# A change to a kernel

A Trainium2 kernel in raw Bass. Each change is traced through the code before it is run; then its result is given, and at the end why.

## The inputs

From the reference program:

~~~python
D_MODEL = 1024
BATCH = 1
SEQ = 2048
DEPTH = 1
N_HEADS = 8
N_KV_HEADS = 2
HEAD_DIM = 64
GROUP = N_HEADS // N_KV_HEADS
ATTN_WIDTH = N_HEADS * HEAD_DIM
KV_WIDTH = N_KV_HEADS * HEAD_DIM
WINDOW = 128
BLOCK = 128
SSM_WIDTH = D_MODEL // 2
SSM_CH = 16
SSM_GROUPS = SSM_WIDTH // SSM_CH
SSM_STATE = 64
DT_MIN = 1e-3
DT_MAX = 1e-1
D_FF = 2816
CONV_WIDTH = 3
N_BRANCH = 2
IN_WIDTH = ATTN_WIDTH + 2 * KV_WIDTH + SSM_WIDTH + N_BRANCH * D_MODEL
EPS = 1e-6
NEG_INF = -1e30
kernel_name = "hybrid_gqa_s5_convffn_encoder"
~~~

The reference program's inputs, by name, type and shape:

~~~text
x: float32 [1, 2048, 1024]
norm_mix_pre: float32 [1, 1024]
w_in: float32 [1, 1024, 3328]
attn_sink: float32 [1, 8]
lam_re_f: float32 [1, 32, 64]
lam_im_f: float32 [1, 32, 64]
log_dt_f: float32 [1, 32]
b_re_f: float32 [1, 32, 64, 16]
b_im_f: float32 [1, 32, 64, 16]
c_re_f: float32 [1, 32, 16, 64]
c_im_f: float32 [1, 32, 16, 64]
lam_re_b: float32 [1, 32, 64]
lam_im_b: float32 [1, 32, 64]
log_dt_b: float32 [1, 32]
b_re_b: float32 [1, 32, 64, 16]
b_im_b: float32 [1, 32, 64, 16]
c_re_b: float32 [1, 32, 16, 64]
c_im_b: float32 [1, 32, 16, 64]
ssm_d: float32 [1, 512]
w_glu: float32 [1, 512, 512]
b_glu: float32 [1, 512]
w_branch_attn: float32 [1, 512, 1024]
w_branch_ssm: float32 [1, 512, 1024]
w_out: float32 [1, 1024, 1024]
norm_mix_post: float32 [1, 1024]
norm_ffn_pre: float32 [1, 1024]
w_ffn_gate: float32 [1, 1024, 2816]
w_ffn_up: float32 [1, 1024, 2816]
conv_w: float32 [1, 3, 2816]
conv_b: float32 [1, 2816]
w_ffn_down: float32 [1, 2816, 1024]
norm_ffn_post: float32 [1, 1024]
~~~

## The kernel

This version passes the check below. Parts that the changes do not touch are left out, as marked.

~~~python
import math
from contextlib import ExitStack
import concourse.bass as bass
import concourse.mybir as mybir
F32 = mybir.dt.float32
F32R = mybir.dt.float32r
BF16 = mybir.dt.bfloat16
I32 = mybir.dt.int32
ALU = mybir.AluOpType
ACT = mybir.ActivationFunctionType
AX_X = mybir.AxisListType.X
P = 128
TOK = 2048
# ... lines 14 to 19 left out
SSM, SSM_CH, SSM_N = 512, 16, 64
GROUPS = SSM // SSM_CH
# ... lines 22 to 25 left out
BANK = 512
# ... lines 27 to 29 left out
SSM_L = 8
SSM_J = TOK // SSM_L
# ... lines 32 to 46 left out
    def sem(self, name):
        self.handles.append(self.nc.alloc_semaphore(f"{self.tag}_{name}", self.lowest + len(self.handles)))
        return self.handles[-1]
    def pool_dma_sem(self, name):
        return self.nc.alloc_semaphore(f"{self.tag}_{name}", max(self.nc.free_semaphores))
def carve(region, shapes):
    views, used = {}, 0
    for name, (partitions, sizes) in shapes.items():
        axes = "abcde"[:len(sizes)]
        views[name] = region[0:partitions, used:used + math.prod(sizes)].rearrange(
# ... lines 57 to 62 left out
def over_tiles(engine, step, ahead=None, after_first=None):
# ... lines 64 to 84 left out
class NormTranspose:
# ... lines 86 to 140 left out
    def scalar(self, act, psum):
# ... lines 142 to 148 left out
        def keep_hi(i, s):
            t = i * RING + s
            act.wait_ge(self.turned, t + 3)
            act.activation(self.feat_hi[:, :, bass.ds(t * P, P)], psum[:, s % 2, :, :], ACT.Copy)\
# ... lines 153 to 175 left out
    def tensor(self, pe, psum, banks, ws):
# ... lines 177 to 183 left out
        def quarter(i, s):
            cols = bass.ds(i * BANK, BANK)
            for k in range(s * KD // RING, (s + 1) * KD // RING):
                last = split_products(pe, banks[:, bass.ds(i, 1), :], ws.hi[:, 0, k], ws.lo[:, 0, k],
# ... lines 188 to 236 left out
def stage_project_in(nc, x, gain, w_in, qkv, u_scratch, gate_scratch, bases):
    with ExitStack() as ctx:
# ... lines 239 to 243 left out
        banks = m.psum("banks", [P, 8, BANK])
        turn_psum = banks[:, 4:8, :].rearrange("p (s b) (k t) -> p s (b k) t", s=2, t=P)
# ... lines 246 to 259 left out
        def _(sync):
            nt.load(sync, ws, [(s, w_in, slice(s * P, (s + 1) * P)) for s in range(2)])
# ... lines 262 to 274 left out
        def _(pe):
            def product(i, s):
                b = i * 2 + s
                pe.wait_ge(ws.lo_ready, b + 1)
                for c in range(CHUNKS):
                    pe.wait_ge(chunk_free, b * CHUNKS + c + 1)
                    for k in range(KD):
                        cols = slice(c * BANK, (c + 1) * BANK)
                        last = split_products(pe, banks[:, s * CHUNKS + c, :], ws.hi[:, s, k], ws.lo[:, s, k],
# ... lines 284 to 286 left out
            nt.tensor(pe, turn_psum, banks, ws)
# ... lines 288 to 292 left out
        def _(act):
# ... lines 294 to 297 left out
            for first, count, dest, kind in parts:
                dest_rows = dest.rearrange("(b p) t -> b p t", p=P)
                with act.Fori(0, count // 2) as i:
                    for s in range(2):
# ... lines 302 to 304 left out
                        for c in range(CHUNKS):
                            ws.wait_chunk(act, b + first, c)
                            if kind == "by chunk":
                                out = rows_out[:, s, :].rearrange("p (l j) -> p j l", l=SSM_L)
                                n = BANK // SSM_L
                                out = out[:, c * n:(c + 1) * n, :]
                                src = banks[:, s * CHUNKS + c, :].rearrange("p (j l) -> p j l", l=SSM_L)
                            else:
                                out = rows_out[:, s, c * BANK:(c + 1) * BANK]
                                src = banks[:, s * CHUNKS + c, :]
                            func = ACT.Sigmoid if kind == "sigmoid" else ACT.Copy
# ... lines 316 to 320 left out
def stage_gate_up(nc, x_mid, gain, w_gate, w_up, conv_w, conv_b, f_scratch):
    with ExitStack() as ctx:
# ... lines 323 to 328 left out
        banks = m.psum("banks", [P, 8, BANK])
        turn_psum = banks[:, 4:8, :].rearrange("p (s b) (k t) -> p s (b k) t", s=2, t=P)
# ... lines 331 to 347 left out
        def _(sync):
            nt.load(sync, ws, [(s, weights, slice(0, P)) for s, weights in enumerate((w_gate, w_up))])
# ... lines 350 to 353 left out
        def _(pe):
            def product(i, s):
                pe.wait_ge(ws.lo_ready, i * 2 + s + 1)
                for c in range(CHUNKS):
                    pe.wait_ge(up_read if s else gate_read, i * CHUNKS + c + 1)
                    for k in range(KD):
                        cols = slice(c * BANK, (c + 1) * BANK)
                        last = split_products(pe, banks[:, s * CHUNKS + c, :], ws.hi[:, s, k], ws.lo[:, s, k],
# ... lines 362 to 364 left out
            nt.tensor(pe, turn_psum, banks, ws)
# ... lines 366 to 370 left out
        def _(act):
# ... lines 372 to 379 left out
            with act.Fori(0, KF) as i:
                act.wait_ge(gate_free, i + 1)
                for c in range(CHUNKS):
                    ws.wait_chunk(act, i * 2, c)
                    act.activation(gate[:, 1 + c * BANK:1 + (c + 1) * BANK], banks[:, c, :], ACT.Copy)\
# ... lines 385 to 388 left out
        def _(dve):
# ... lines 390 to 406 left out
            def times_up(i):
                dve.wait_ge(gelu_done, i + 2)
                for c in range(CHUNKS):
                    cols = slice(c * BANK, (c + 1) * BANK)
                    ws.wait_chunk(dve, i * 2 + 1, c)
                    dve.tensor_tensor(conv[:, cols], conv[:, cols], banks[:, CHUNKS + c, :], ALU.mult)\
# ... lines 413 to 493 left out
def stage_down(nc, f_scratch, w_down, gain, x_mid, out):
    with ExitStack() as ctx:
        m = Pool(nc, ctx, "dn")
        pn = PostNorm(m, x_mid, gain, out)
        KH = KF // 2
# ... lines 499 to 522 left out
        def _(sync):
            def load_tile(half, t):
                for h in range(2):
                    sync.wait_ge(f_lo_ready, t * 2 + (half * TILES * 2 + h + 1))
# ... lines 527 to 551 left out
        def _(pe):
            def tile(i, s, half, first=False, last=False):
                n = i * 2 + (half * TILES + s)
                pe.wait_ge(y_free, n + 1)
                for k in range(KF):
                    if k % KH == 0:
                        pe.wait_ge(f_lo_ready, n * 2 + (k // KH + 3))
                    if first and k % 2 == 0:
                        pe.wait_ge(w_lo_ready, half * PAIRS + k // 2 + 1)
                    done = split_products(pe, y[:, s], f_hi[:, s, k], f_lo[:, s, k],
                                          w_hi[:, k], w_lo[:, k], k == 0, k == KF - 1)
                    if last and k % 2 and k < KF - 1:
                        done.then_inc(w_used, 1)
                done.then_inc(y_done, 1)
            for half in range(2):
                tile(0, 0, half, first=True)
                tile(0, 1, half)
                with pe.Fori(1, TILES // 2 - 1) as i:
                    for s in range(2):
                        tile(i, s, half)
                tile(TILES // 2 - 1, 0, half)
                tile(TILES // 2 - 1, 1, half, last=half == 0)
        @block.scalar
        def _(act):
            def split_hi(i, s, halves=range(2)):
                n = i * 2 + s
                for h in halves:
                    act.wait_ge(y_done, n + 1)
                    act.wait_ge(f_in[h], n * 16 + 16)
                    act.activation(f_hi[:, s, h * KH:(h + 1) * KH], f_raw[:, h], ACT.Copy)\
                        .then_inc(f_hi_ready, 1)
            def split_weights_hi(half, pairs):
                for a in pairs:
                    g = half * PAIRS + a
                    act.wait_ge(w_in[g % RAW], g // RAW * 16 + 16)
                    if half and a < PAIRS - 1:
                        act.wait_ge(w_used, a + 1)
                    elif half:
                        act.wait_ge(y_done, TILES + 2)
                    act.activation(w_hi[:, 2 * a:2 * a + 2], w_raw[:, g % RAW], ACT.Copy).then_inc(w_hi_ready, 1)
# ... lines 592 to 614 left out
        def _(dve):
            def split_lo(i, s, halves=range(2)):
                n = i * 2 + s
                for h in halves:
                    dve.wait_ge(f_hi_ready, n * 2 + h + 1)
                    part = slice(h * KH, (h + 1) * KH)
                    dve.tensor_tensor(f_lo[:, s, part], f_raw[:, h], f_hi[:, s, part].bitcast(F32),
                                      ALU.subtract).then_inc(f_lo_ready, 1)
            def split_weights_lo(half, pairs):
                for a in pairs:
                    g = half * PAIRS + a
# ... lines 626 to 661 left out
def stage_branches(nc, attn_scratch, y_scratch, gate_scratch, w_glu, b_glu, w_attn, w_ssm, merged_scratch):
    with ExitStack() as ctx:
# ... lines 664 to 673 left out
        banks = m.psum("banks", [P, 8, BANK])
# ... lines 675 to 694 left out
        def _(sync):
            with nc.allow_non_contiguous_dma(reason="512 bias values"):
                sync.dma_start(bias[:], b_glu.rearrange("(k p) -> p k", p=P)).then_inc(bias_in, 16)
            ws.load(sync, w_glu, 0, 0, 0, slice(0, P))
            for c in range(CHUNKS):
                cols = slice(c * BANK, (c + 1) * BANK)
                sync.dma_start(y[:, :, cols], y_scratch.rearrange("(k p) t -> p k t", p=P)[:, :, cols])\
                    .then_inc(y_in[c], 16)
            ws.load(sync, w_glu, 1, 0, 1, slice(P, 2 * P))
# ... lines 704 to 720 left out
        def _(pe):
            ws.start(pe)
            def product(b, s, x_hi, x_lo, first=False):
                pe.wait_ge(ws.lo_ready, b + 1)
                for c in range(CHUNKS):
# ... lines 726 to 728 left out
                    for k in range(K):
                        cols = slice(c * BANK, (c + 1) * BANK)
                        last = split_products(pe, banks[:, s * CHUNKS + c, :], ws.hi[:, s, k], ws.lo[:, s, k],
# ... lines 732 to 746 left out
        def _(act):
            act.wait_ge(bias_in, 16)
            for c in range(CHUNKS):
                cols = slice(c * BANK, (c + 1) * BANK)
                act.wait_ge(y_in[c], 16)
                act.activation(y_hi[:, :, cols], y[:, :, cols], ACT.Copy).then_inc(hi_ready, 1)
            for k in range(K):
                act.wait_ge(rows_in[k], 16)
                act.activation(attn_hi[:, k], rows[:, k], ACT.Copy).then_inc(hi_ready, 1)
            for b in range(K):
                for c in range(CHUNKS):
                    ws.wait_chunk(act, b, c)
                    bank = banks[:, b % 2 * CHUNKS + c, :]
                    act.activation(bank, bank, ACT.Sigmoid, bias=bias[:, b:b + 1]).then_inc(sigmoid_ready, 1)
            for k in range(K):
                act.wait_ge(glu_done, K * CHUNKS)
                act.activation(y_hi[:, k].rearrange(by_token, l=SSM_L), y[:, k].rearrange(by_chunk, l=SSM_L),
                               ACT.Copy).then_inc(hi_ready, 1)
# ... lines 765 to 772 left out
        def _(dve):
# ... lines 774 to 777 left out
            for c in range(CHUNKS):
                cols = slice(c * BANK, (c + 1) * BANK)
# ... lines 780 to 787 left out
            for b in range(K):
                for c in range(CHUNKS):
                    dve.wait_ge(sigmoid_ready, b * CHUNKS + c + 1)
                    cols = slice(c * BANK, (c + 1) * BANK)
                    dve.tensor_tensor(y[:, b, cols], y[:, b, cols], banks[:, b % 2 * CHUNKS + c, :], ALU.mult)\
# ... lines 793 to 796 left out
            for k in range(K):
                dve.wait_ge(hi_ready, CHUNKS + K + k + 1)
                dve.tensor_tensor(y_lo[:, k].rearrange(by_token, l=SSM_L), y[:, k].rearrange(by_chunk, l=SSM_L),
                                  y_hi[:, k].bitcast(F32).rearrange(by_token, l=SSM_L), ALU.subtract)\
                    .then_inc(lo_ready, 1)
            def merge(i, s, last=False):
                n = i * 2 + s
                for h in range(2):
                    dve.wait_ge(gates_in[s][h], i * 16 + 16)
                    for c in range(CHUNKS):
                        ws.wait_chunk(dve, n * 2 + (K + h), c)
                        cols = slice(c * BANK, (c + 1) * BANK)
                        dve.tensor_tensor(rows[:, 2 * s + h, cols], rows[:, 2 * s + h, cols],
                                          banks[:, h * CHUNKS + c, :], ALU.mult).then_inc(gated, 1)
# ... lines 811 to 821 left out
def stage_out(nc, merged_scratch, w_out, gain, x, x_mid):
    with ExitStack() as ctx:
# ... lines 824 to 865 left out
        def _(pe):
            def tile(i, s, first=False):
# ... lines 868 to 870 left out
                for k in range(KD):
                    if first:
                        pe.wait_ge(w_lo_ready, k + 1)
                    for h in range(2):
                        cols = slice(h * BANK, (h + 1) * BANK)
                        done = split_products(pe, y[:, s, h], g_hi[:, s, k], g_lo[:, s, k],
                                              w_hi[:, k, cols], w_lo[:, k, cols], k == 0, k == KD - 1)
                done.then_inc(y_done, 1)
# ... lines 879 to 885 left out
        def _(act):
            def split_hi(i, s):
                act.wait_ge(y_done, i * 2 + s + 1)
                act.wait_ge(g_in[s], i * 16 + 16)
                act.activation(g_hi[:, s], g_raw[:, s], ACT.Copy).then_inc(g_hi_ready, 1)
# ... lines 891 to 897 left out
            for k in range(KD):
                act.wait_ge(w_in[k], 16)
                act.activation(w_hi[:, k], w_raw[:, k], ACT.Copy).then_inc(w_hi_ready, 1)
# ... lines 901 to 931 left out
class Steps:
    def __init__(self, engine, done):
        self.engine, self.done, self.count = engine, done, 0
    def __call__(self, instruction):
        instruction.then_inc(self.done, 1)
        self.count += 1
        self.engine.wait_ge(self.done, self.count)
def complex_product(step, engine, out, x, y, temp, conjugate=False):
# ... lines 940 to 952 left out
def scaled_product(step, engine, out, x, scale, y, temp, kind=ALU.mult):
# ... lines 954 to 971 left out
QS = GROUPS // 2
LC = SSM_L * SSM_CH
SPAN = 2 * SSM_L - 1
POWERS = SSM_L + 1
SCAN_I = 16
SCAN_J = SSM_J // SCAN_I
class SsmBases:
    def __init__(self, params, memory):
        self.params, self.memory = params, memory
        v = carve(memory, {
# ... lines 982 to 984 left out
            "bbar_temp": (P, (QS, SSM_CH)), "power_temp": (P, (SSM_L, QS))})
# ... lines 986 to 988 left out
    def enter(self, m, temp):
        names = ("lam_re lam_im log_dt dt x em1 turns r scale scale_bits half s c s2 c2 cosm1 a_re a_im am1_re "
# ... lines 991 to 997 left out
    def load(self, nc, sync):
        op, params = self.op, self.params
        with nc.allow_non_contiguous_dma(reason="2048 values each, once"):
            for d in range(2):
# ... lines 1002 to 1006 left out
                for e in range(2):
                    steps = p_log_dt.rearrange("(a q e) -> e a q", a=1, e=2)[e]
                    sync.dma_start(op["log_dt"][e * SSM_N:(e + 1) * SSM_N, d], steps.broadcast_to([SSM_N, QS]))\
# ... lines 1010 to 1017 left out
    def compute(self, engine):
# ... lines 1019 to 1023 left out
        for r in range(2):
            step(engine.memset(rising[:, :, r, 0, :], 1.0 - r))
            step(engine.memset(falling[:, :, r, SSM_L, :], 1.0 - r))
        def tt(out, a, b, kind):
            step(engine.tensor_tensor(out, a, b, kind))
        def ts(out, a, x, kind, y=None, kind2=None):
            if y is None:
                step(engine.tensor_scalar(out, a, x, None, kind))
            else:
                step(engine.tensor_scalar(out, a, x, y, kind, kind2))
        def exp_minus_1(out, x):
            ts(op["x"], x, -87.0, ALU.max, 88.0, ALU.min)
            reduce_argument(step, engine, op["r"], op["x"], op["turns"], LN2, op["t1"])
            horner(step, engine, op["t0"], op["r"], [1 / 1, 1 / 2, 1 / 6, 1 / 24, 1 / 120, 1 / 720, 1 / 5040, 1 / 40320])
            tt(op["t0"], op["t0"], op["r"], ALU.mult)
            ts(op["t1"], op["turns"], 127.0, ALU.add, 2.0 ** 23, ALU.mult)
            step(engine.tensor_copy(scale_int, op["t1"]))
            step(engine.tensor_copy(op["scale"], scale_int.bitcast(F32)))
            tt(op["t0"], op["t0"], op["scale"], ALU.mult)
            ts(op["scale"], op["scale"], -1.0, ALU.add)
            tt(out, op["t0"], op["scale"], ALU.add)
        engine.wait_ge(self.lam_loaded, 16 * 8)
        tt(op["den"], lam_re, lam_re, ALU.mult)
        tt(op["t0"], lam_im, lam_im, ALU.mult)
        tt(op["den"], op["den"], op["t0"], ALU.add)
        engine.sem_inc(self.den_ready, 1)
        exp_minus_1(op["dt"], log_dt)
        step(engine.tensor_copy(op["scale"], scale_int.bitcast(F32)))
        tt(op["dt"], op["t0"], op["scale"], ALU.add)
        tt(op["half"], lam_re, op["dt"], ALU.mult)
        exp_minus_1(op["em1"], op["half"])
        tt(op["x"], lam_im, op["dt"], ALU.mult)
        reduce_argument(step, engine, op["r"], op["x"], op["turns"], TWO_PI, op["t1"])
        ts(op["r"], op["r"], 0.25, ALU.mult)
        tt(op["t0"], op["r"], op["r"], ALU.mult)
        horner(step, engine, op["s"], op["t0"], [1.0, -1 / 6, 1 / 120, -1 / 5040, 1 / 362880])
        tt(op["s"], op["s"], op["r"], ALU.mult)
        horner(step, engine, op["c"], op["t0"], [1.0, -1 / 2, 1 / 24, -1 / 720, 1 / 40320, -1 / 3628800])
        scaled_product(step, engine, op["s2"], op["s"], 2.0, op["c"], op["t1"])
        scaled_product(step, engine, op["c2"], op["s"], -2.0, op["s"], op["t1"])
        ts(op["c2"], op["c2"], 1.0, ALU.add)
        scaled_product(step, engine, op["s"], op["s2"], 2.0, op["c2"], op["t1"])
        scaled_product(step, engine, op["cosm1"], op["s2"], -2.0, op["s2"], op["t1"])
        ts(op["c"], op["cosm1"], 1.0, ALU.add)
        ts(op["t1"], op["em1"], 1.0, ALU.add)
        tt(op["a_re"], op["t1"], op["c"], ALU.mult)
        tt(op["a_im"], op["t1"], op["s"], ALU.mult)
        tt(op["am1_re"], op["em1"], op["c"], ALU.mult)
        tt(op["am1_re"], op["am1_re"], op["cosm1"], ALU.add)
        engine.wait_ge(self.inv_ready, 1)
        tt(op["co_re"], op["am1_re"], lam_re, ALU.mult)
        tt(op["t0"], op["a_im"], lam_im, ALU.mult)
        tt(op["co_re"], op["co_re"], op["t0"], ALU.add)
        tt(op["co_re"], op["co_re"], op["inv"], ALU.mult)
        tt(op["co_im"], op["a_im"], lam_re, ALU.mult)
        tt(op["t0"], op["am1_re"], lam_im, ALU.mult)
        tt(op["co_im"], op["co_im"], op["t0"], ALU.subtract)
        tt(op["co_im"], op["co_im"], op["inv"], ALU.mult)
        engine.wait_ge(self.b_loaded, 16 * 4)
        for d in range(2):
            def over_channels(value):
                return value[:, d].rearrange("p (q a) -> p q a", a=1).broadcast_to([P, QS, SSM_CH])
            complex_product(step, engine, [bbar[:, d, r] for r in range(2)],
                            [over_channels(op["co_re"]), over_channels(op["co_im"])],
                            [b_raw[:, d, r] for r in range(2)], bbar_temp)
        for r, part in enumerate(("a_re", "a_im")):
            step(engine.tensor_copy(rising[:, :, r, 1, :], op[part]))
        for n in (1, 2, 4):
            for d in range(2):
                last = [rising[:, d, r, n:n + 1, :].broadcast_to([P, n, QS]) for r in range(2)]
                complex_product(step, engine, [rising[:, d, r, n + 1:2 * n + 1, :] for r in range(2)], last,
                                [rising[:, d, r, 1:n + 1, :] for r in range(2)], power_temp[:, 0:n])
        for k in range(SSM_L):
            step(engine.tensor_copy(falling[:, :, :, k, :], rising[:, :, :, SSM_L - k, :]))
        for d in range(2):
            for r in range(2):
                step(engine.tensor_copy(leaps[d][:, r, 0, :], rising[:, d, r, SSM_L, :]))
            for n in (1, 2, 4, 8):
                last = [leaps[d][:, r, n - 1:n, :].broadcast_to([P, n, QS]) for r in range(2)]
                complex_product(step, engine, [leaps[d][:, r, n:2 * n, :] for r in range(2)], last,
                                [leaps[d][:, r, 0:n, :] for r in range(2)], power_temp[:, 0:n])
def stage_mixers(nc, qkv, sink, attn_scratch, u_scratch, bases, ssm_d, y_scratch):
    with ExitStack() as ctx:
# ... lines 1107 to 1113 stand in the diff
        states = [m.sb(f"states{d}", [P, 2, QS, SSM_J + 1]) for d in range(2)]
        scans = [ChunkScan(m, d, states[d], bases.leaps[d], d == 1) for d in range(2)]
        with ExitStack() as part:
            chunks_into_states(nc, Pool(nc, part, "si"), u_scratch, into, states)
        with ExitStack() as part:
            attention_and_scan(nc, Pool(nc, part, "at"), region, qkv, sink, attn_scratch, scans)
        with ExitStack() as part:
            states_to_outputs(nc, Pool(nc, part, "so"), region, u_scratch, y_scratch, outof, local, states)
def ssm_tables(nc, m, bases, ssm_d, outof, into, local):
    ident = m.sb("ident", [P, P])
    params, bbar, rising, falling = bases.params, bases.bbar, bases.rising, bases.falling
    c_rows = m.sb("c_rows", [P, 2, 2, 4, 2 * SSM_N])
    c_t = m.sb("c_t", [P, 2, 2, QS, SSM_CH])
    d_rows = m.sb("d_rows", [2 * SSM_CH, QS, SSM_CH])
    d_diag = m.sb("d_diag", [2 * SSM_CH, QS, SSM_CH])
    d_mask = m.sb("d_mask", [2 * SSM_CH, SSM_CH])
    b_pair = m.sb("b_pair", [P, 2, 2, QS, 2, SSM_CH])
    b_table = [[m.sb(f"b_table{d}{r}", [P, QS, SSM_L, SSM_CH]) for r in range(2)] for d in range(2)]
    table_temp = m.sb("table_temp", [P, QS, POWERS, SSM_CH])
    kernels = m.sb("kernels", [2 * SSM_CH, QS, SPAN, SSM_CH])
    banks = m.psum("banks", [P, 8, BANK])
    c_loaded = m.sem("c_loaded")
    d_loaded = m.sem("d_loaded")
    ident_ready = m.sem("ident_ready")
    c_turned = m.sem("c_turned")
    c_copied = m.sem("c_copied")
    dve_step = m.sem("dve_step")
    pool_step = m.sem("pool_step")
    b_table_ready = [m.sem("b_table_ready0"), m.sem("b_table_ready1")]
    outof_ready = [m.sem("outof_ready0"), m.sem("outof_ready1")]
    kernels_done = m.sem("kernels_done")
    kernels_copied = m.sem("kernels_copied")
    kernels_ready = m.sem("kernels_ready")
    into_turned = m.sem("into_turned")
    into_copied = m.sem("into_copied")
    local_placed = m.sem("local_placed")
    b_pair_ready = m.sem("b_pair_ready")
    PER_BANK = BANK // LC
    ON_DVE = 11
    block = m.ctx.enter_context(nc.Block())
    def place_local(engine, e):
        mine = local.rearrange("p (q e) m -> p e q m", e=2)[:, e]
        engine.wait_ge(kernels_ready, 1)
        for l in range(SSM_L):
            engine.dma_start(mine[l * SSM_CH:(l + 1) * SSM_CH],
                             kernels[e * SSM_CH:(e + 1) * SSM_CH, :, SSM_L - 1 - l:2 * SSM_L - 1 - l, :]
                             .rearrange("c q k o -> c q (k o)")).then_inc(local_placed, 16)
        engine.wait_ge(local_placed, 2 * SSM_L * 16)
    @block.sync
    def _(sync):
        for d in range(2):
            for r in range(2):
                rows = params[d][5 + r].rearrange("(w g) c n -> (g c) w n", w=4)
                for twice in range(2):
                    sync.dma_start(c_rows[:, d, r, :, twice * SSM_N:(twice + 1) * SSM_N], rows).then_inc(c_loaded, 16)
        for e in range(2):
            rows = ssm_d.rearrange("(a q e c) -> e a q c", a=1, e=2, c=SSM_CH)[e]
            sync.dma_start(d_rows[e * SSM_CH:(e + 1) * SSM_CH], rows.broadcast_to([SSM_CH, QS, SSM_CH]))\
                .then_inc(d_loaded, 16)
        place_local(sync, 0)
    @block.scalar
    def _(act):
        act.wait_ge(b_pair_ready, 1)
        for d in range(2):
            for r in range(2):
                for e in range(2):
                    half = slice(e * SSM_N, (e + 1) * SSM_N)
                    act.activation(b_pair[half, d, r, :, e], bbar[half, d, r], ACT.Copy).then_inc(b_pair_ready, 1)
        for d in range(2):
            for r in range(2):
                act.wait_ge(c_turned, d * 2 + r + 1)
                turned = banks[:, d * 2 + r, :].rearrange("p (q e c) -> p q e c", e=2, c=SSM_CH)
                for e in range(2):
                    half = slice(e * SSM_N, (e + 1) * SSM_N)
                    act.activation(c_t[half, d, r], turned[half, :, e], ACT.Copy, scale=1.0 - 2.0 * r).then_inc(c_copied, 1)
        for n in range(4):
# ... lines 1190 to 1197 stand in the diff
        def power(table, d, k0, n, r):
            return table[:, d, r, k0:k0 + n, qs].rearrange("p k (q a) -> p q k a", a=1)\
                .broadcast_to([P, n_q, n, SSM_CH])
        def per_group(values, n):
            return values[:, qs].rearrange("p q (a c) -> p q a c", a=1).broadcast_to([P, n_q, n, SSM_CH])
        for d in range(2):
            source, k0 = ((falling, 1), (rising, 0))[d]
            complex_product(step, engine, [b_table[d][r][:, qs] for r in range(2)],
                            [power(source, d, k0, SSM_L, r) for r in range(2)],
                            [per_group(bbar[:, d, r], SSM_L) for r in range(2)], table_temp[:, qs, 0:SSM_L])
            engine.sem_inc(b_table_ready[d], 1)
        for d in range(2):
            engine.wait_ge(c_copied, 4 * (d + 1))
            source = (rising, falling)[d]
            complex_product(step, engine, [outof[d][r][:, qs] for r in range(2)],
                            [power(source, d, 0, POWERS, r) for r in range(2)],
                            [per_group(c_t[:, d, r], POWERS) for r in range(2)], table_temp[:, qs], conjugate=True)
            engine.sem_inc(outof_ready[d], 1)
    @block.gpsimd
    def _(pool):
        step = Steps(pool, pool_step)
        step(pool.memset(ident[:], 0.0))
        step(pool.affine_select(out=ident[:], in_=ident[:], compare_op=ALU.not_equal, fill=1.0,
                                base=0, pattern=[[-1, P]], channel_multiplier=1))
        pool.sem_inc(ident_ready, 1)
        step(pool.memset(b_pair[:], 0.0))
        pool.sem_inc(b_pair_ready, 1)
        tables(pool, step, slice(ON_DVE, QS))
        pool.wait_ge(d_loaded, 32)
        step(pool.tensor_tensor(d_mask[:], ident[0:2 * SSM_CH, 0:SSM_CH], ident[0:2 * SSM_CH, SSM_CH:2 * SSM_CH],
                                ALU.add))
        step(pool.tensor_tensor(d_diag[:], d_rows[:], d_mask[:].rearrange("p (a c) -> p a c", a=1)
                                .broadcast_to([2 * SSM_CH, QS, SSM_CH]), ALU.mult))
        pool.sem_inc(ident_ready, 1)
    @block.vector
    def _(dve):
        step = Steps(dve, dve_step)
        tables(dve, step, slice(0, ON_DVE))
        copied = Steps(dve, kernels_copied)
        for d in range(2):
            for b in range(QS // PER_BANK):
                dve.wait_ge(kernels_done, d * (QS // PER_BANK) + b + 1)
                mine = kernels[:, b * PER_BANK:(b + 1) * PER_BANK]
                found = banks[0:2 * SSM_CH, b % 4, :].rearrange("c (q k o) -> c q k o", q=PER_BANK, o=SSM_CH)
                if d == 0:
                    copied(dve.tensor_copy(mine[:, :, SSM_L - 1:SPAN], found))
                else:
                    step(dve.tensor_tensor(mine[:, :, SSM_L - 1], mine[:, :, SSM_L - 1],
                                           found[:, :, SSM_L - 1], ALU.add))
                    copied(dve.tensor_copy(mine[:, :, 0:SSM_L - 1], found[:, :, 0:SSM_L - 1]))
        dve.wait_ge(ident_ready, 2)
        step(dve.tensor_tensor(kernels[:, :, SSM_L - 1], kernels[:, :, SSM_L - 1], d_diag[:], ALU.add))
        dve.sem_inc(kernels_ready, 1)
    @block.tensor
    def _(pe):
        pe.wait_ge(ident_ready, 1)
        pe.wait_ge(c_loaded, 16 * 8)
        for d in range(2):
            for r in range(2):
                for w in range(4):
                    turn = pe.transpose(banks[:, d * 2 + r, w * P:(w + 1) * P], c_rows[:, d, r, w], ident[:])
                turn.then_inc(c_turned, 1)
        for d in range(2):
            pe.wait_ge(b_table_ready[d], 2)
            for r in range(2):
                for b in range(4):
                    n = (d * 2 + r) * 4 + b
                    if n >= 4:
                        pe.wait_ge(into_copied, n - 3)
                    for a in range(4):
                        turn = pe.transpose(banks[:, 4 + b, a * P:(a + 1) * P],
                                            b_table[d][r][:, b * 4 + a].rearrange("p l c -> p (l c)"), ident[:])
                    turn.then_inc(into_turned, 1)
        pe.wait_ge(c_copied, 8)
        pe.wait_ge(b_pair_ready, 9)
        for d in range(2):
            pe.wait_ge(outof_ready[d], 2)
            k0 = 0 if d == 0 else 1
            for b in range(QS // PER_BANK):
                n = d * (QS // PER_BANK) + b
                if n >= 4:
                    pe.wait_ge(kernels_copied, n - 3)
                for j in range(PER_BANK):
                    q = b * PER_BANK + j
                    for r in range(2):
                        done = pe.matmul(banks[0:2 * SSM_CH, b % 4, j * LC:(j + 1) * LC],
                                         b_pair[:, d, r, q].rearrange("p e c -> p (e c)"),
                                         outof[d][r][:, q, k0:k0 + SSM_L].rearrange("p k c -> p (k c)"),
                                         start=r == 0, stop=r == 1)
                done.then_inc(kernels_done, 1)
def attention_and_scan(nc, m, region, qkv, sink, attn_scratch, scans):
# ... lines 1289 to 1291 left out
    views = carve(region, {"bias": (P, (N_HEADS, KEYS)), "q": (HEAD, (2, N_HEADS, P)), "k": (HEAD, (2, N_KV, KEYS)),
# ... lines 1293 to 1347 left out
    def keys_of(kind):
        lo, hi = {"first": (1, 3), "middle": (0, 3), "last": (0, 2)}[kind]
        return lo, hi, slice(lo * P, hi * P)
# ... lines 1351 to 1360 left out
    def _(sync):
        sync.dma_start(sinks[:], row_broadcast(sink)).then_inc(sinks_in, 16)
        def load(i, s, kind, following):
            lo, hi, part = keys_of(kind)
# ... lines 1365 to 1368 left out
            sync.dma_start(k[:, s, :, part], k_rows[:, :, keys]).then_inc(k_in[s], 16)
            sync.dma_start(v_rows[:, s, part], v_src[:, keys]).then_inc(v_in[s], 16)
# ... lines 1371 to 1388 left out
    def _(pe):
        def turn_values(i, s, kind):
            lo, hi, part = keys_of(kind)
# ... lines 1392 to 1396 left out
        def score(i, s, kind, h):
            lo, hi, part = keys_of(kind)
# ... lines 1399 to 1402 left out
            pe.matmul(s_psum[:, h % 2, part], q[:, s, h, :], k[:, s, h // group, part],
                      start=True, stop=True).then_inc(scores_done, 1)
        def turn_probs(i, s, kind, h):
            lo, hi, part = keys_of(kind)
# ... lines 1407 to 1413 left out
        def weigh(i, s, kind, h):
            lo, hi, part = keys_of(kind)
# ... lines 1416 to 1468 left out
    def _(dve):
        def mask(i, s, kind, h):
            part = keys_of(kind)[2]
# ... lines 1472 to 1475 left out
            dve.tensor_tensor_reduce(neg_scores[:, h % 2, part], s_psum[:, h % 2, part], bias[:, h, part],
# ... lines 1477 to 1479 left out
        def scan_parts(i, s, h, phase):
            b = i * 2 + s
            if phase == "within":
                n = b * 2 + (h // 4 - 1)
                if not isinstance(n, int) or n >= 0:
                    scan.part(dve, scan.within(n), h % 4)
            elif phase == "of last":
                n = (b - TILES // 2) * N_HEADS + h
                if n < SCAN_J - 1:
                    for part in range(4):
                        scan.part(dve, scan.of_last(n), part)
            elif phase == "into next":
                for part in range(h * 3 // 2, (h + 1) * 3 // 2):
                    n = (b - (TILES // 2 + 2)) * 3 + part // 4
                    scan.part(dve, scan.into_next(n), part % 4)
        def copy_values(i, s, kind):
            lo, hi, part = keys_of(kind)
            dve.wait_ge(v_turned, i * 2 + s + 1)
            dve.tensor_copy(v[:, s, lo:hi].rearrange("p a b -> p (a b)"), v_psum[:, part]).then_inc(v_ready, 1)
# ... lines 1499 to 1544 left out
        dve.sem_inc(scans[0].done, 1)
# ... lines 1546 to 1556 left out
        with dve.Fori(TILES // 4 + 1, TILES // 2 - 1) as i:
            for s in range(2):
                attend(i, s, "middle", "middle", "into next")
        attend(TILES // 2 - 1, 0, "middle", "last", "into next")
# ... lines 1561 to 1564 left out
    def _(act):
        def exponentials(i, s, kind, h):
            part = keys_of(kind)[2]
# ... lines 1568 to 1570 left out
            act.activation(probs[:, h % 2, part], neg_scores[:, h % 2, part], ACT.Exp, scale=-1.0,
                           bias=neg_top[:, s, h:h + 1], accum_out=sums[:, s, h:h + 1]).then_inc(exp_done, 1)
        def copy_turned(i, s, kind, h):
            part = keys_of(kind)[2]
# ... lines 1575 to 1577 left out
            act.activation(probs_t[:, h % 2, part], p_psum[:, h % 2, part], ACT.Copy).then_inc(probs_t_ready, 1)
# ... lines 1579 to 1581 left out
        def copy_out(i, s):
# ... lines 1583 to 1585 left out
            act.activation(attn_t[:, s], a_psum[:], ACT.Copy).then_inc(out_ready, 1)
# ... lines 1587 to 1599 left out
                        sink_part(*before)
                    if h == 5:
                        copy_out(*before)
        act.sem_inc(exp_done, 2)
        act.sem_inc(probs_t_ready, 2)
        for s in range(2):
            act.sem_inc(stored[s], 16)
        exponentials(0, 0, "first", 0)
        over_blocks(act, attend)
        sink_part(TILES // 2 - 1, 1)
        copy_out(TILES // 2 - 1, 1)
        for s in range(2):
            act.wait_ge(stored[s], (TILES // 2 + 1) * 16)
class ChunkScan:
    PER_STEP = 5
    def __init__(self, m, d, states, leaps, on_pool):
        self.d, self.on_pool, self.leaps = d, on_pool, leaps
        self.grid = states[:, :, :, 1 - d:1 - d + SSM_J].rearrange("p r q (j i) -> p r q j i", i=SCAN_I)
        self.end = SCAN_I - 1 if d == 0 else 0
        self.by_re = m.sb(f"by_re{d}", [P, 2, QS, SCAN_J])
        self.by_im = m.sb(f"by_im{d}", [P, 2, QS, SCAN_J])
    def add_semaphores(self, m):
        self.done = m.sem(f"scan_done{self.d}")
        self.start = m.sem(f"scan_start{self.d}")
    def within(self, i):
        now, last = (i + 1, i) if self.d == 0 else (SCAN_I - 2 - i, SCAN_I - 1 - i)
        target, source = (self.grid[:, :, :, :, bass.ds(n, 1)].rearrange("p r q j i -> p r q (j i)")
                          for n in (now, last))
        return target, source, slice(0, 1), SCAN_J, i * self.PER_STEP + 1
    def of_last(self, i):
        now, last = (i + 1, i) if self.d == 0 else (SCAN_J - 2 - i, SCAN_J - 1 - i)
        target, source = (self.grid[:, :, :, bass.ds(n, 1), self.end] for n in (now, last))
        return target, source, slice(SCAN_I - 1, SCAN_I), 1, i * self.PER_STEP + (self.PER_STEP * (SCAN_I - 1) + 1)
    def into_next(self, i):
        targets, sources = slice(1, SCAN_J), slice(0, SCAN_J - 1)
        now = i
        if self.d == 1:
            targets, sources = sources, targets
            now = SCAN_I - 1 - i
        target = self.grid[:, :, :, targets, bass.ds(now, 1)].rearrange("p r q j i -> p r q (j i)")
        return (target, self.grid[:, :, :, sources, self.end], bass.ds(i, 1), SCAN_J - 1,
                i * self.PER_STEP + (self.PER_STEP * (SCAN_I + SCAN_J - 2) + 1))
    def part(self, engine, step, n):
        target, source, power, blocks, before = step
        by_re, by_im = self.by_re[:, :, :, 0:blocks], self.by_im[:, :, :, 0:blocks]
        done = self.done
        engine.wait_ge(done, before + n)
        if self.on_pool:
            engine.sem_inc(self.start, 1)
        if n < 2:
            factor = self.leaps[:, n, power, :].rearrange("p k (q b) -> p k q b", b=1)\
                .broadcast_to([P, 2, QS, blocks])
            engine.tensor_tensor((by_re, by_im)[n], source, factor, ALU.mult).then_inc(done, 1)
        elif n == 2:
            engine.tensor_tensor(target, target, by_re, ALU.add).then_inc(done, 1)
        else:
            engine.tensor_tensor(target[:, 0:1], target[:, 0:1], by_im[:, 1:2], ALU.subtract).then_inc(done, 1)
            engine.tensor_tensor(target[:, 1:2], target[:, 1:2], by_im[:, 0:1], ALU.add).then_inc(done, 1)
    def over_blocks(self, engine):
        with engine.Fori(0, SCAN_J - 1) as i:
            for n in range(4):
                self.part(engine, self.of_last(i), n)
    def run(self, engine):
        engine.sem_inc(self.done, 1)
        with engine.Fori(0, SCAN_I - 1) as i:
            for n in range(4):
                self.part(engine, self.within(i), n)
        self.over_blocks(engine)
        with engine.Fori(0, SCAN_I - 1) as i:
            for n in range(4):
                self.part(engine, self.into_next(i), n)
def load_chunks(engine, u, u_scratch, u_in, side):
    u_chunks = u_scratch.rearrange("(g c) (l j) -> l c g j", c=SSM_CH, l=SSM_L)
    for half in range(2):
        groups = slice(half * GROUPS // 2, (half + 1) * GROUPS // 2)
        for l in range(side, SSM_L, 2):
            engine.dma_start(u[l * SSM_CH:(l + 1) * SSM_CH, groups], u_chunks[l, :, groups]).then_inc(u_in[half], 16)
def chunks_into_states(nc, m, u_scratch, into, states):
    u = m.sb("u", [P, GROUPS, SSM_J])
    banks = m.psum("banks", [P, 8, BANK])
# ... lines 1680 to 1717 stand in the diff
    banks = m.psum("banks", [P, 8, BANK])
    u_in = [m.sem("u_in0"), m.sem("u_in1")]
    y_done = m.sem("y_done")
    y_ready = m.sem("y_ready")
    stored = [m.sem("stored0"), m.sem("stored1")]
    y_chunks = y_scratch.rearrange("(g c) (l j) -> l c g j", c=SSM_CH, l=SSM_L)
    block = m.ctx.enter_context(nc.Block())
    @block.sync
    def _(sync):
        load_chunks(sync, u, u_scratch, u_in, 0)
        with sync.Fori(0, QS // 4) as i:
            for s in range(2):
                sync.wait_ge(y_ready, i * 4 + s * 2 + 2)
                for l in range(SSM_L):
                    sync.dma_start(y_chunks[l, :, bass.ds((i * 2 + s) * 4, 4), :], y[l * SSM_CH:(l + 1) * SSM_CH, s])\
                        .then_inc(stored[s], 16)
        for s in range(2):
            sync.wait_ge(stored[s], QS // 4 * SSM_L * 16)
    @block.tensor
    def _(pe):
        def own_tokens(q):
            for e in range(2):
                pe.matmul(banks[:, q % 4 * 2 + e, 0:SSM_J], local[:, 2 * q + e, :], u[:, 2 * q + e, :],
                          start=True, stop=False)
        pe.wait_ge(u_in[0], 16 * SSM_L)
        for q in range(4):
            own_tokens(q)
        for q in range(QS):
            for e in range(2):
                half = slice(e * SSM_N, (e + 1) * SSM_N)
                bank = banks[:, q % 4 * 2 + e, 0:SSM_J]
                for d in range(2):
                    for r in range(2):
                        done = pe.matmul(bank, outof[d][r][half, q, 1 - d:1 - d + SSM_L].rearrange("p k c -> p (k c)"),
                                         states[d][half, r, q, d:d + SSM_J],
                                         start=False, stop=d == 1 and r == 1)
            done.then_inc(y_done, 1)
            if 1 <= q < QS - 3:
                pe.wait_ge(y_ready, q)
                if q + 3 == QS // 2:
                    pe.wait_ge(u_in[1], 16 * SSM_L)
                own_tokens(q + 3)
    @block.scalar
    def _(act):
        load_chunks(act, u, u_scratch, u_in, 1)
        for q in range(QS):
            act.wait_ge(y_done, q + 1)
            if q >= 4 and q % 2 == 0:
                act.wait_ge(stored[q // 2 % 2], q // 4 * SSM_L * 16)
            act.activation(y[:, q // 2 % 2, q % 2 * 2:q % 2 * 2 + 2], banks[:, q % 4 * 2:q % 4 * 2 + 2, 0:SSM_J],
                           ACT.Gelu_apprx_tanh).then_inc(y_ready, 1)
LAM_NAMES = ("lam_re", "lam_im", "log_dt", "b_re", "b_im", "c_re", "c_im")
def hybrid_layer(nc, t):
    def scratch(name, shape):
        return nc.dram_tensor(name, shape, F32, kind="Internal").ap()
    qkv = scratch("qkv", (ATTN + 2 * KV, TOK))
    u = scratch("u", (SSM, TOK))
    gates = scratch("gates", (2 * D, TOK))
    attn = scratch("attn", (ATTN, TOK))
    y = scratch("y_ssm", (SSM, TOK))
    merged = scratch("merged", (D, TOK))
    x_mid = scratch("x_mid", (TOK, D))
    f = scratch("f", (FF, TOK))
    params = [[t[f"{name}_{direction}"] for name in LAM_NAMES] for direction in "fb"]
    with nc.sbuf_tensor("bases", [P, RING * D], F32) as memory:
        bases = SsmBases(params, memory)
        stage_project_in(nc, t["x"], t["norm_mix_pre"], t["w_in"], qkv, u, gates, bases)
        stage_mixers(nc, qkv, t["attn_sink"], attn, u, bases, t["ssm_d"], y)
    stage_branches(nc, attn, y, gates, t["w_glu"], t["b_glu"], t["w_branch_attn"], t["w_branch_ssm"], merged)
    stage_out(nc, merged, t["w_out"], t["norm_mix_post"], t["x"], x_mid)
    stage_gate_up(nc, x_mid, t["norm_ffn_pre"], t["w_ffn_gate"], t["w_ffn_up"], t["conv_w"], t["conv_b"], f)
    stage_down(nc, f, t["w_ffn_down"], t["norm_ffn_post"], x_mid, t["out"])
def kernel(**inputs):
    import numpy as np
    from concourse import bacc
    from concourse.bass_utils import run_bass_kernel_spmd
    nc = bacc.Bacc("TRN2", target_bir_lowering=False, num_devices=1)
    arrays, tensors = {}, {}
    for name, value in inputs.items():
        array = np.ascontiguousarray(value)
# ... lines 1798 to 1805 left out
~~~

## The check

Each version is built for the chip and then run in the instruction-level simulator with its race detector on. The run must end, and the outputs must be finite and agree with the reference within bounds. A version can fail by a data race, a semaphore race, a deadlock, NaN or inf, wrong values, a read of memory that it has not written, or a refusal by the build. The simulator fills memory that was never written with NaN and refuses most reads of bytes that still belong to an earlier tile.

## Change 1, to the kernel above

~~~diff
--- before.py
+++ after.py
@@ -1107,7 +1107,7 @@
         m = Pool(nc, ctx, "sm")
         outof = [[m.sb(f"outof{d}{r}", [P, QS, POWERS, SSM_CH]) for r in range(2)] for d in range(2)]
         region = m.sb("region", [P, 2 * 2 * QS * P])
-        into = region[:].rearrange("p (d r q s) -> p d r q s", d=2, r=2, q=QS)
+        into = region[:].rearrange("p (d q e r n) -> p d q e r n", d=2, q=QS, e=2, r=2)
         local = m.sb("local", [P, GROUPS, LC])
         with ExitStack() as part:
             ssm_tables(nc, Pool(nc, part, "st"), bases, ssm_d, outof, into, local)
@@ -1190,8 +1190,9 @@
             for b in range(4):
                 act.wait_ge(into_turned, n * 4 + b + 1)
                 d, r = n // 2, n % 2
-                act.activation(into[:, d, r, b * 4:(b + 1) * 4].rearrange("p a b -> p (a b)"),
-                               banks[:, 4 + b, :], ACT.Copy).then_inc(into_copied, 1)
+                act.activation(into[:, d, b * 4:(b + 1) * 4, :, r],
+                               banks[:, 4 + b, :].rearrange("p (q e n) -> p q e n", q=4, e=2), ACT.Copy)\
+                    .then_inc(into_copied, 1)
         place_local(act, 1)
     def tables(engine, step, qs):
         n_q = qs.stop - qs.start
@@ -1680,38 +1681,42 @@
     u_in = [m.sem("u_in0"), m.sem("u_in1")]
     edge_zero = m.sem("edge_zero")
     into_done = m.sem("into_done")
-    into_copied = m.sem("into_copied")
+    into_copied = [m.sem("into_copied0"), m.sem("into_copied1")]
     block = m.ctx.enter_context(nc.Block())
     @block.sync
     def _(sync):
         load_chunks(sync, u, u_scratch, u_in, 0)
     @block.tensor
     def _(pe):
-        for q in range(QS):
-            if q % (QS // 2) == 0:
-                pe.wait_ge(u_in[q // (QS // 2)], 16 * SSM_L)
+        for g in range(GROUPS):
+            if g % (GROUPS // 2) == 0:
+                pe.wait_ge(u_in[g // (GROUPS // 2)], 16 * SSM_L)
+            if g >= 8:
+                for d in range(2):
+                    pe.wait_ge(into_copied[d], 2 * (g - 7))
             for d in range(2):
-                n = q * 2 + d
-                if n >= 8:
-                    pe.wait_ge(into_copied, n - 7)
-                for r in range(2):
-                    for e in range(2):
-                        half = slice(e * SSM_N, (e + 1) * SSM_N)
-                        done = pe.matmul(banks[half, n % 8, r * SSM_J:(r + 1) * SSM_J], into[:, d, r, q, half],
-                                         u[:, 2 * q + e, :], start=True, stop=True)
-                done.then_inc(into_done, 1)
+                done = pe.matmul(banks[:, g % 8, d * SSM_J:(d + 1) * SSM_J],
+                                 into[:, d, g // 2, g % 2].rearrange("p r n -> p (r n)"), u[:, g, :],
+                                 start=True, stop=True)
+            done.then_inc(into_done, 1)
+    def lay_out(copy, g, d):
+        q, e = g // 2, g % 2
+        for r in range(2):
+            copy(states[d][e * SSM_N:(e + 1) * SSM_N, r, q, 1 - d:1 - d + SSM_J],
+                 banks[r * SSM_N:(r + 1) * SSM_N, g % 8, d * SSM_J:(d + 1) * SSM_J]).then_inc(into_copied[d], 1)
     @block.scalar
     def _(act):
         load_chunks(act, u, u_scratch, u_in, 1)
-        for n in range(2 * QS):
-            q, d = n // 2, n % 2
-            act.wait_ge(into_done, n + 1)
-            act.activation(states[d][:, :, q, 1 - d:1 - d + SSM_J],
-                           banks[:, n % 8, :].rearrange("p (r j) -> p r j", r=2), ACT.Copy).then_inc(into_copied, 1)
+        for g in range(GROUPS):
+            act.wait_ge(into_done, g + 1)
+            lay_out(lambda out, part: act.activation(out, part, ACT.Copy), g, 0)
     @block.vector
     def _(dve):
         dve.memset(states[0][:, :, :, 0:1], 0.0).then_inc(edge_zero, 1)
         dve.memset(states[1][:, :, :, SSM_J:SSM_J + 1], 0.0).then_inc(edge_zero, 1)
+        for g in range(GROUPS):
+            dve.wait_ge(into_done, g + 1)
+            lay_out(dve.tensor_copy, g, 1)
 def states_to_outputs(nc, m, region, u_scratch, y_scratch, outof, local, states):
     u = region[:].rearrange("p (g j) -> p g j", g=GROUPS)
     y = m.sb("y", [P, 2, 4, SSM_J])
~~~

### Trace

1. Hunks in order.
 - `into` becomes a `(d q e r n)` view of `region`.
 - The ACT copy in `ssm_tables` writes `into[:, d, b*4:(b+1)*4, :, r]` from bank `4 + b`.
 - In `chunks_into_states`, `into_copied` becomes two semaphores.
 - The PE loop runs over 32 groups and writes both halves of bank `g % 8` with M=128.
 - `lay_out` adds half-partition copies: ACT takes d=0 and DVE takes d=1, each incrementing `into_copied[d]`.
 - DVE gains a loop after its two memsets.

2. Does the new view of `region` fit? The row is 2\*2\*16\*128 = 8192 elements. With d=2, q=16, e=2, r=2, n comes to 64, and 2\*16\*2\*2\*64 = 8192. Strides are d 4096, q 256, e 128, r 64, n 1. The size is unchanged, so no SBUF is added.

3. Does the ACT copy put the right columns there? The transpose input is `b_table[d][r][:, b * 4 + a]`, with partitions (e n) and columns (l c). Its transpose has partitions (l c) and columns a\*128 + e\*64 + n, so the source view `(q e n)` with q=4, e=2 names each column correctly.
 - The destination is [P, 4, 2, 64] with strides 256, 128, 1, the same shape as the source.
 - Trip n=0, b=0 (d=0, r=0) writes q 0..3 at r=0. Trip n=1 writes the same q at r=1, 64 elements later. The last, n=3, b=3, writes d=1, q 12..15, r=1.
 - All 8192 columns are written once. `into_copied` of that stage still gets one increment per copy, and PE still waits `n - 3` there. This closes on the loop bounds.

4. Is the new matmul right?
 - `into[:, d, g // 2, g % 2]` is [P, 2, 64], contiguous, giving 128 stationary columns. The moving operand `u[:, g, :]` has 256 columns. The output is 128 partitions by 256 fp32, half a 2 KiB bank.
 - For g=0, output partition r\*64+n holds the sum over (l c) of the (r, n) table for q=0, e=0 times u of group 0. The old code computed the same value into `half` e from `u[:, 2 * q + e, :]`.
 - For g=17, q=8, e=1. For g=31, q=15, e=1. The values agree.

5. Two matmuls with `start=True` share a bank. Does the second spoil the first? The Trainium skill's PSUM page says `first_mm` clears bits over the bank, not data. Each half is complete after one matmul, so nothing accumulates afterwards and columns 0:256 survive.

6. Are the input waits kept? `u_in[0]` is awaited at g=0 and `u_in[1]` at g=16, each for 128. `load_chunks` puts four DMAs per half on sync and four on ACT, 8\*16 = 128. Half 0 holds groups 0..15. The boundary matches.

7. Is a bank reused too early? At g=8, bank 0 is reused and PE waits `into_copied[0] >= 2` and `into_copied[1] >= 2`. Group 0 gives two increments per d (r=0, 1). At g=20 the wait is 26, meaning groups 0..12 are copied, and group 12 used bank 4, which is 20 % 8. At g=31 the wait is 48, groups 0..23, and bank 7 was last used by group 23. Each semaphore has one incrementing engine, so no different increment can meet a wait.

8. Does `done.then_inc(into_done, 1)` cover both matmuls? It hangs on the d=1 matmul. Matmuls complete in program order, so d=0 has landed too. Readers wait `g + 1`, and the total is 32. There is no cycle: PE runs at most eight groups ahead, and both readers need only `into_done`.

9. Are the copies' shapes and places right? `lay_out` for g=1, r=0 reads bank partitions 0..63 and writes `states[d][64:128, 0, 0, ...]`; for g=0, r=1 it reads 64..127 and writes 0..63. Both sides are [64, 256], with starts on quadrant boundaries. Each operand takes its partitions from dim 0. The vector page's held model treats input and output start quadrants separately, which is a matter of timing. PSUM reads of fp32 by ACT and DVE are legal.
 - Over g 0..31 and r 0..1, every (e half, r, q) is written once in both `states`.

10. Do the memsets meet the copies? `states[0]` copies write columns 1..256 and the memset writes column 0. `states[1]` copies write 0..255 and the memset writes column 256. They are disjoint, and all state columns are written before `attention_and_scan`.

11. Who touches a bank at the same moment? After group 0, ACT waits `act.wait_ge(into_done, g + 1)` with value 1 and reads `banks[0:64, 0, 0:256]`. DVE waits `dve.wait_ge(into_done, g + 1)`, also value 1, and reads `banks[0:64, 0, 256:512]`. Then both go to partitions 64..127 of bank 0.
 - The columns are disjoint, but the bank and the 32-partition quadrants are the same.
 - Is there any wait between them? `into_copied[0]` and `into_copied[1]` are awaited only by PE. Neither reader waits on the other.

12. Could something else keep them apart? ACT first issues eight DMAs in `load_chunks`, but PE's wait for `u_in[0]` needs ACT's loads anyway, so ACT is normally parked at the wait when group 0 lands. DVE has only two memsets before it. A middle trip, g=12, releases both with value 13 on bank 4; the last, g=31, does so on bank 7. The two drift only by their copy lengths, up to the eight-bank slack, so overlap on the early groups is expected.
 - Before the change, one ACT instruction read the whole bank `n % 8` and DVE read none.

13. Does a read beside a read count? The Trainium skill's PSUM page states that ScalarE-read with VectorE-read on one bank × quadrant raises `PSUM_COLLISION`, disjoint columns included, and that colliding reads return wrong data. The guard must go by bank × quadrant, not by address. The printed code has no such guard here. How strictly the race detector treats two reads is not shown.

14. Weighing: layout, arithmetic, counts, bank reuse and operand forms all close. The one fault is ACT and DVE reading the same bank and quadrants on the same release of `into_done`, from group 0 on. The forecast is a PSUM bank conflict reported as a data race; if the detector lets two reads by, the version should pass with right values.

Verdict before the run: it fails with a data race (chance of passing: 36 in 100).

### Result

The version failed with a data race.

~~~text
PsumBankConflict: PSUM bank conflict (core 0): Activation READ(si_banks) and the earlier DVE READ(si_banks) both use PSUM bank 0, partitions 0-31, and nothing orders them: the earlier instruction is DVE instruction #125 and engine Activation is only synchronized with DVE instructions through #122.
Prior Instruction I-2501 : DVE TensorCopy wait:S[si_into_done]>=1 out=[dt.float32@sm_states1_set:[[8224, 64], [1, 256]]] in=[dt.float32@si_banks_set+256:[[4096, 64], [1, 256]]]  update:S[si_into_copied1]++1
Current Instruction I-2401 : ACT Activation wait:S[si_into_done]>=1 out=[dt.float32@sm_states0_set+1:[[8224, 64], [1, 256]]] in=[dt.float32@si_banks_set:[[4096, 64], [1, 256]], 0, 1, 0] func=ActivationFunctionType.Copy  update:S[si_into_copied0]++1
~~~

## Trying a fix

Step 11 found it. `si_into_done` at 1 releases DVE's copy from `si_banks+256` and Activation's from `si_banks`, both bank 0, partitions 0-31. DVE is ordered only through #122, not #125. Giving each `d` its own bank separates the readers without an engine-to-engine wait.

~~~diff
--- before.py
+++ after.py
@@ -1692,9 +1692,9 @@
             if g % (GROUPS // 2) == 0:
                 pe.wait_ge(u_in[g // (GROUPS // 2)], 16 * SSM_L)
-            if g >= 8:
+            if g >= 4:
                 for d in range(2):
-                    pe.wait_ge(into_copied[d], 2 * (g - 7))
+                    pe.wait_ge(into_copied[d], 2 * (g - 3))
             for d in range(2):
-                done = pe.matmul(banks[:, g % 8, d * SSM_J:(d + 1) * SSM_J],
+                done = pe.matmul(banks[:, g % 4 * 2 + d, 0:SSM_J],
                                  into[:, d, g // 2, g % 2].rearrange("p r n -> p (r n)"), u[:, g, :],
                                  start=True, stop=True)
@@ -1704,5 +1704,5 @@
         for r in range(2):
             copy(states[d][e * SSM_N:(e + 1) * SSM_N, r, q, 1 - d:1 - d + SSM_J],
-                 banks[r * SSM_N:(r + 1) * SSM_N, g % 8, d * SSM_J:(d + 1) * SSM_J]).then_inc(into_copied[d], 1)
+                 banks[r * SSM_N:(r + 1) * SSM_N, g % 4 * 2 + d, 0:SSM_J]).then_inc(into_copied[d], 1)
     @block.scalar
     def _(act):
~~~

Activation now reads only even banks and DVE only odd ones. Reuse comes after four groups: at g=4 both waits ask for 2, so group 0 is copied; at g=31 they ask for 56, so groups 0 to 27 are, and 27 last used banks 6 and 7. Both waits precede both matmuls. No memory is added. The remaining risk is a later fault that the early stop hid, such as one in the copies between partition halves. Chance of passing: 90 in 100.

The patched version passed the check.

The run confirms that with one bank per `d` no reported conflict remains, and that the half-partition copies pass with right values; the patched version was not run on a chip. The patch cures the fault without ordering ACT against DVE. It gives up having both halves of a group in one bank, so PE may run four groups ahead, not the eight of step 8.

## Why change 1 failed

The deciding rule, in the Trainium skill's PSUM page and in the message, is that two engines conflict by bank and quadrant, reads against reads and disjoint columns included. In the starting kernel these lines were protected because ACT alone read these banks, one instruction per bank, and DVE copied nothing out of them.

A chip would be harmed if the reads overlap: the page measured an error notification and mostly wrong data for ScalarE against VectorE reads. No chip run is shown.

The trace in hindsight. Steps 11 and 13 decided it: the first found the unordered pair, and the second supplied the rule from the PSUM page.

The recounts hold: step 7's waits of 26 at g=20 and 48 at g=31, step 6's 128, and step 2's 8192.

The result settles step 13's doubt, "How strictly the race detector treats two reads is not shown": the detector rejects an unordered read beside a read. Step 12's expectation that the reads overlap in time is not shown by a run; the message reports missing order. The patched version keeps the view, stationary layout and copy order of steps 2, 3, 4 and 9, so its pass agrees with those closings in the simulator.

To carry over. When a change splits the evacuation of one PSUM bank between ScalarE and VectorE, check that the two never touch the same bank and quadrant without a wait between them. Disjoint columns do not help, and neither does the fact that both only read.
